# A change to a kernel

A Trainium2 kernel in raw Bass. Each change is traced through the code before it is run; then its result is given, and at the end why.

## The inputs

From the reference program:

~~~python
D_MODEL = 1024
BATCH = 1
SEQ = 128
DEPTH = 4
DEC_BATCH = 1
DEC_SEQ = 512
PAST_LEN = 128
GRID_W = 64
N_MIXERS = 3
N_HEADS = 16
N_KV_HEADS = 4
HEAD_DIM = D_MODEL // N_HEADS
Q_PER_KV = N_HEADS // N_KV_HEADS
QKV_DIM = (N_HEADS + 2 * N_KV_HEADS) * HEAD_DIM
WINDOW = 128
BLOCK = 128
ROPE_THETA = 10000.0
POOL_WINDOWS = (2, 4, 8, 16)
N_POOL_GROUPS = 4
POOL_GROUP_DIM = D_MODEL // N_POOL_GROUPS
N_FFT_GROUPS = 4
FFT_GROUP_DIM = D_MODEL // N_FFT_GROUPS
D_FF = ((8 * D_MODEL // 3 + 127) // 128) * 128
CONV_W = 3
EPS = 1e-6
NEG_INF = -1e30
N_ATTN_LAYERS = (DEPTH + 2) // 3
N_POOL_LAYERS = (DEPTH + 1) // 3
N_FFT_LAYERS = DEPTH // 3
kernel_name = 'hybrid_diffusion_prefix_trunk_step'
_drawn_inputs = setup_inputs
def setup_inputs(seed: int = 0) -> dict:
    key = jax.random.key(seed)
    ks = jax.random.split(key, 24)
    def nrm(k, shape, scale=1.0):
        return jax.random.normal(k, shape, jnp.float32) * scale
    cache_shape = (DEC_BATCH, N_ATTN_LAYERS, PAST_LEN, N_KV_HEADS, HEAD_DIM)
    return {
        'x_prompt': nrm(ks[0], (BATCH, SEQ, D_MODEL)),
        'x_sample': nrm(ks[1], (DEC_BATCH, DEC_SEQ, D_MODEL)),
        'cache_k': nrm(ks[2], cache_shape),
        'cache_v': nrm(ks[3], cache_shape),
        'c': nrm(ks[4], (DEC_BATCH, D_MODEL)),
        'c_ctx': nrm(ks[5], (D_MODEL,)),
        'norm_mix': 1.0 + nrm(ks[6], (DEPTH, D_MODEL), 0.1),
        'norm_ffn': 1.0 + nrm(ks[7], (DEPTH, D_MODEL), 0.1),
        'ada_w': nrm(ks[8], (DEPTH, D_MODEL, 6 * D_MODEL), 0.5 * D_MODEL ** -0.5),
        'ada_b': nrm(ks[9], (DEPTH, 6 * D_MODEL), 0.02),
        'attn_w_qkv': nrm(ks[10], (N_ATTN_LAYERS, D_MODEL, QKV_DIM), D_MODEL ** -0.5),
        'attn_q_norm': 1.0 + nrm(ks[11], (N_ATTN_LAYERS, HEAD_DIM), 0.1),
        'attn_k_norm': 1.0 + nrm(ks[12], (N_ATTN_LAYERS, HEAD_DIM), 0.1),
        'attn_sink': nrm(ks[13], (N_ATTN_LAYERS, N_HEADS)),
        'attn_w_o': nrm(ks[14], (N_ATTN_LAYERS, N_HEADS * HEAD_DIM, D_MODEL), (N_HEADS * HEAD_DIM) ** -0.5),
        'pool_w': nrm(ks[15], (N_POOL_LAYERS, N_POOL_GROUPS, POOL_GROUP_DIM, POOL_GROUP_DIM), POOL_GROUP_DIM ** -0.5),
        'pool_scale': 1.0 + nrm(ks[16], (N_POOL_LAYERS, D_MODEL), 0.1),
        'fnet_w': nrm(ks[17], (N_FFT_LAYERS, D_MODEL, D_MODEL), D_MODEL ** -0.5),
        'ffn_w_in': nrm(ks[18], (DEPTH, D_MODEL, 2 * D_FF), D_MODEL ** -0.5),
        'ffn_conv_w': nrm(ks[19], (DEPTH, CONV_W, 2 * D_FF), CONV_W ** -0.5),
        'ffn_conv_b': nrm(ks[20], (DEPTH, 2 * D_FF), 0.02),
        'ffn_w_out': nrm(ks[21], (DEPTH, D_FF, D_MODEL), D_FF ** -0.5),
    }
def setup_inputs(seed=0):
    import zlib
    import numpy as np
    out = dict(_drawn_inputs(seed))
    spreads = {}
    factors = {'cache_k': 3.174, 'attn_q_norm': 8.0, 'attn_sink': 8.0, 'ffn_conv_b': 5.079}
    for name, (base, spread) in spreads.items():
        noise = np.random.default_rng([zlib.crc32(name.encode()), seed]).standard_normal(out[name].shape)
        drawn = base * np.exp(spread * noise) if base else spread * noise
        out[name] = __import__('jax').numpy.asarray(drawn.astype(out[name].dtype))
    for name, factor in factors.items():
        out[name] = (out[name] * factor).astype(out[name].dtype)
    return out
~~~

## The kernel

This version passes the check below. Parts that the changes do not touch are left out, as marked.

~~~python
from contextlib import ExitStack
import numpy as np
import concourse.bass as bass
from concourse import mybir
F32 = mybir.dt.float32
F32R = mybir.dt.float32r
ALU = mybir.AluOpType
ACT = mybir.ActivationFunctionType
P = 128
D = 1024
KT = D // P
LAT, CTX = 512, 128
LAT0, CTX0 = 1, 514
NT = 644
NH = NT // 2
DEPTH = 4
KINDS = ("attn", "pool", "fnet", "attn")
HD = 64
NHEADS = 16
FF = 2816
FT = FF // P
HALF = FT // 2
AW = 256
NCH = 6 * D // AW
CT = AW // P
EPS = 1e-6
NEG = -1e30
POOL_PAD = 8
POOL_W = 672
# ... lines 30 to 34 left out
SH0 = NT - 2
UNIT0 = [sum(MIX_UNITS[k] + FFN_UNITS for k in KINDS[:i]) for i in range(DEPTH + 1)]
SQ0 = [sum(2 * KT + (10 if k == "attn" else 0) for k in KINDS[:i]) for i in range(DEPTH)]
RMS0 = [sum(2 + (10 if k == "attn" else 0) for k in KINDS[:i]) for i in range(DEPTH)]
# ... lines 39 to 41 left out
        self.eng, self.sem, self.n, self.off = eng, sem, 0, 0
    def link(self, ins):
        self.n += 1
        ins.then_inc(self.sem, 1)
        self.eng.wait_ge(self.sem, self.n + self.off)
# ... lines 47 to 51 left out
def build(nc, t):
    with ExitStack() as ctx:
        def sb(name, shape, dt=F32, stack=None):
            return (stack or ctx).enter_context(nc.sbuf_tensor(name, shape, dt))
        def sem(name):
            return ctx.enter_context(nc.semaphore(name))
# ... lines 58 to 72 left out
        pool_gate = sb("pool_gate", [P, KT, 2])
        conv = sb("conv", [P, DEPTH * 2 * FT, 4])
# ... lines 75 to 91 stand in the diff
            gate_act = sb("gate_act", [P, NT], F32, a)
            prod = sb("prod", [P, NT], F32, a)
            scaled = [sb(f"scaled{s}", [P, NT], F32, a) for s in range(2)]
        tmp_store = sb("tmp_store", [P, 6 * (NT + 12)])
# ... lines 96 to 98 left out
        with ExitStack() as a:
            qkv = sb("qkv", [P, 12, NT], F32, a)
            v_tok = sb("v_tok", [P, 5, 256], F32, a)
            ck = sb("ck", [P, 2, P], F32, a)
            cv = sb("cv", [P, 256], F32, a)
            rope_cos = sb("rope_cos", [P, LAT], F32, a)
# ... lines 105 to 111 stand in the diff
        with ExitStack() as a:
# ... lines 113 to 122 left out
            tab_raw = sb("tab_raw", [P, 10, 512], F32, a)
# ... lines 124 to 130 stand in the diff
        raw_in = [sem(f"raw_in{s}") for s in range(2)]
# ... lines 132 to 135 left out
        setup_done = sem("setup_done")
        sq_made = sem("sq_made")
# ... lines 138 to 143 stand in the diff
        conv_init = sem("conv_init")
        rms_made = sem("rms_made")
        rstd_made = sem("rstd_made")
# ... lines 147 to 159 left out
        qk_ready = sem("qk_ready")
# ... lines 161 to 170 left out
        ol_made = sem("ol_made")
# ... lines 172 to 175 left out
        tabl_made = sem("tabl_made")
# ... lines 177 to 179 left out
        out_sent = sem("out_sent")
# ... lines 181 to 185 left out
        def rms_base(layer, second):
            return RMS0[layer] + (1 + (10 if KINDS[layer] == "attn" else 0) if second else 0)
# ... lines 188 to 191 left out
        def halves(ap):
            return ap.rearrange("p (a b) -> p a b", a=2)
# ... lines 194 to 196 left out
        for layer, kind in enumerate(KINDS):
# ... lines 198 to 205 left out
            for half in range(2):
                units += [(KT, t["w_in"], (2 * layer + half) * 2 * HALF + n) for n in range(2 * HALF)]
# ... lines 208 to 214 stand in the diff
        N_SETUP = 5 + 2 * len(PADS)
        STAGE_IN = (5, 6, 6, 11)
        TOKEN_BLOCKS = [LAT0 + P * n for n in range(LAT // P)] + [CTX0]
        KEYS = ((128, 384), (0, 384), (0, 384), (0, 256), (128, 256))
        BLOCKS = ((1, 2, 3), (0, 1, 2, 3), (0, 1, 2, 3), (0, 1, 3), (1,))
        WORK = [(nb, tile) for nb in range(5) for tile in range(KT)]
        block = ctx.enter_context(nc.Block())
        @block.sync
        def _(sp):
            def load_unit(u, par, k, src):
                if not isinstance(u, int) or u >= 2:
                    sp.wait_ge(lo_made, u - 1)
                sp.dma_start(w_raw[par][:, 0:k, :], src).then_inc(raw_in[par], 16)
# ... lines 228 to 231 left out
            def load_chunk(c, par, src):
                if not isinstance(c, int) or c >= 2:
                    sp.wait_ge(ada_mm, c - 1)
                sp.dma_start(ada_w[par][:], src).then_inc(ada_in[par], 16)
# ... lines 236 to 244 left out
            sp.dma_start(x[:], t["x"]).then_inc(x_in, 16)
            for c in range(2, FIRST_CHUNKS):
                load_chunk(c, c % 2, chunk_rows(c))
            for layer, kind in enumerate(KINDS):
                u0 = UNIT0[layer]
                if layer:
                    load_units(u0, 2)
                    sp.wait_ge(unit_done, u0)
                a = layer // 3
                if kind == "attn":
                    for dst, src in ((rope_cos[:], t["rope_cos"]), (rope_sin[:], t["rope_sin"]),
                                     (band[:], t["band"]), (ck[:], t["cache_k"][a]), (cv[:], t["cache_v"][a])):
                        sp.dma_start(dst, src).then_inc(stage_in, 16)
                elif kind == "pool":
                    sp.dma_start(inv_count[:], t["inv_count"]).then_inc(stage_in, 16)
                else:
                    for n in range(2):
                        sp.dma_start(tab_raw[:, 5 * n:5 * n + 5, :],
                                     t["dft"][5 * n:5 * n + 5].rearrange("k p c -> p k c")).then_inc(tab_in[n], 16)
                    sp.wait_ge(tabl_made, 1)
                    sp.dma_start(tab_raw[:, 0, :], t["dft"][10]).then_inc(tab_in[0], 16)
                for n in range(MIX_UNITS[kind]):
                    if n >= 2:
                        load_units(u0 + n, 1)
                    if layer == 0 and FIRST_CHUNKS + n < NCH:
                        load_chunk(FIRST_CHUNKS + n, n % 2, chunk_rows(FIRST_CHUNKS + n))
# ... lines 271 to 278 stand in the diff
                    c0 = NCH * (layer + 1) + half * NCH // 2
                    with sp.Fori(0, HALF // 2) as i:
# ... lines 281 to 293 left out
            for o in range(KT):
                wait_taken(sp, UNIT0[DEPTH] - KT + o)
                sp.dma_start(t["y"][:, o, :], x[:, o, :]).then_inc(out_sent, 16)
            sp.wait_ge(out_sent, 16 * (4 + KT))
        @block.gpsimd
        def _(pool):
            pool.memset(ones[:], 1.0).then_inc(setup_done, 1)
            pool.memset(eps[:], EPS).then_inc(setup_done, 1)
            pool.sem_inc(conv_done, 2)
            pool.sem_inc(prod_made, 1)
            pool.sem_inc(fl_made, 1)
            for s in range(2):
                pool.memset(u_pad[s][:], 0.0).then_inc(setup_done, 1)
            pool.memset(rstd[:, SH0:NT], 1.0).then_inc(setup_done, 1)
            for hx in (h_hi, h_lo):
                for a0, n in PADS:
                    pool.memset(hx[:, :, a0:a0 + n].bitcast(F32), 0.0).then_inc(setup_done, 1)
            for layer in range(DEPTH):
                for second in (False, True):
                    m = 2 * layer + second
                    for kk in range(1, KT):
                        pool.wait_ge(sq_made, sq_base(layer, second) + kk + 1)
                        if kk > 1:
                            pool.wait_ge(sq_added, (KT - 1) * m + kk - 1)
# ... lines 318 to 328 stand in the diff
                    for n, (w, b) in enumerate(((w_hi, b_hi), (w_hi, b_lo), (w_lo, b_hi))):
                        for hf in range(2):
                            mm = pe.matmul(ps[:, 2 * par + hf, 0:NH], w[par][:, kk, :],
                                           b[:, hf * NH:(hf + 1) * NH],
                                           start=(kk == 0 and n == 0), stop=(kk == k - 1 and n == 2))
                mm.then_inc(unit_done, 1)
            def h_tiles(kk):
# ... lines 336 to 338 left out
            def unit_pair(u, layer, second):
# ... lines 340 to 343 left out
                for kk in range(KT):
                    pe.wait_ge(hl_made, KT * (2 * layer + second) + kk + 1)
                    for s in range(2):
                        for n, (w, b) in enumerate(((w_hi, h_hi), (w_hi, h_lo), (w_lo, h_hi))):
                            for hf in range(2):
                                mm = pe.matmul(ps[:, 2 * s + hf, 0:NH], w[s][:, kk, :],
                                               b[:, kk, hf * NH:(hf + 1) * NH],
                                               start=(kk == 0 and n == 0), stop=(kk == KT - 1 and n == 2))
                        if kk == KT - 1:
# ... lines 353 to 374 stand in the diff
                    pe.wait_ge(ada_row, c)
                for r in range(2):
                    for j in range(4):
                        mm = pe.matmul(ps[32 * j:32 * j + 32, ADA_ROWS, 0:AW], cond_act[:, 4 * r + j, :],
                                       ada_w[par][:, 4 * r + j, :], start=(r == 0), stop=(r == 1),
                                       skip_group_check=True)
                mm.then_inc(ada_mm, 1)
            def ada_turn(c):
# ... lines 383 to 388 left out
                mm.then_inc(ada_col, 1)
            pe.wait_ge(const_in, 16 * len(CONSTS))
            pe.wait_ge(setup_done, N_SETUP)
# ... lines 392 to 397 left out
            for layer, kind in enumerate(KINDS):
                u0 = UNIT0[layer]
                def first_layers_chunk(n):
# ... lines 401 to 403 left out
                    if layer == 0 and n and c - 1 < NCH:
# ... lines 405 to 434 stand in the diff
                        nb, tile = WORK[w - w0]
# ... lines 436 to 448 stand in the diff
                            mm.then_inc(s_done, 1)
                    def turn(w):
# ... lines 451 to 456 stand in the diff
                                mm = pe.transpose(ps[:, 4 + hd, b * P:(b + 1) * P],
                                                  prob[w % 2][hd][:, b * P:(b + 1) * P], ident[:])
                            mm.then_inc(t_done, 1)
                    def values(w):
                        nb, tile = WORK[w - w0]
                        ga = tile // 4
                        if w - w0 >= 2:
                            pe.wait_ge(ol_made, w - 1)
# ... lines 465 to 472 left out
                        mm.then_inc(o_done, 1)
# ... lines 474 to 480 left out
                    pe.wait_ge(ol_made, 40 * (a + 1))
# ... lines 482 to 487 left out
                elif kind == "pool":
                    for n in range(KT):
                        g = n // 2
                        def ready(kk):
                            pe.wait_ge(hl_made, KT * 2 * layer + 2 * g + kk + 1)
# ... lines 493 to 499 stand in the diff
                            if tb == 0:
                                pe.wait_ge(hl_made, KT * 2 * layer + 2 * g + 2)
                            if tb == 4:
                                pe.wait_ge(ftl_made, 7 * g + 1)
                            elif g:
                                pe.wait_ge(ftl_made, 7 * (g - 1) + (5 if tb == 0 else tb + 1))
                            at = TOKEN_BLOCKS[tb]
# ... lines 507 to 515 stand in the diff
                                pe.wait_ge(ftl_made, 7 * (g - 1) + 5 + c + 1)
                            for tb in range(5):
                                latent = tb < 4
                                out = ps[:, 2 * c, :] if latent else ps[:, 2 * c + 1, 0:CTX]
                                for part in range(2):
# ... lines 521 to 527 stand in the diff
                                                       stop=(tb in (3, 4) and part == 1 and n == 2))
                            mm.then_inc(ft_mm, 1)
# ... lines 530 to 533 left out
                for half in range(2):
                    ub = u0 + MIX_UNITS[kind] + half * (2 * HALF + KT)
                    c0 = NCH * (layer + 1) + half * NCH // 2
# ... lines 537 to 568 left out
        def _(act):
            def split_hi(u, par, k, turn):
                if not isinstance(u, int) or u >= 2:
                    act.wait_ge(unit_done, u - 1)
                act.wait_ge(raw_in[par], turn * 16 + 16)
                act.activation(w_hi[par][:, 0:k, :], w_raw[par][:, 0:k, :], ACT.Copy).then_inc(hi_made, 1)
# ... lines 575 to 577 left out
            def square_free(layer, second, kk):
                m = 2 * layer + second
# ... lines 580 to 586 stand in the diff
                    act.wait_ge(sq_added, (KT - 1) * m)
                    if second and KINDS[layer] == "attn":
                        act.wait_ge(heads_summed, 10 * (layer // 3 + 1))
            def square(kk, src):
                dst = sq_sum if kk == 0 else sq[kk % 2]
                act.activation(dst[:], src, ACT.Square).then_inc(sq_made, 1)
            def square_tile(layer, second, kk):
                if layer == 0 and not second:
                    act.wait_ge(x_in, 16)
                else:
# ... lines 597 to 608 stand in the diff
                shift = 24 if second else 0
                md = mods[layer % 2]
                if not explicit(layer, second):
                    act.wait_ge(gain_made, m + 1)
                    act.activation(h_hi[:, :, SH0:NT], md[:, shift:shift + KT, :], ACT.Copy)
                    for kk in range(KT):
                        for at, n, cnd in STREAMS:
# ... lines 616 to 624 stand in the diff
                    if pooling and kk >= 2:
                        act.wait_ge(pool_made, kk - 1)
                    for at, n, cnd in STREAMS:
# ... lines 628 to 647 left out
            act.wait_ge(setup_done, N_SETUP)
# ... lines 649 to 653 left out
            for layer, kind in enumerate(KINDS):
                u0 = UNIT0[layer]
                norm(layer, False)
                if kind == "attn":
                    a = layer // 3
# ... lines 659 to 678 stand in the diff
                        ga, r = tile // 4, tile % 4
                        lo, hi = KEYS[nb]
                        hi = 512 if nb < 4 else hi
                        for hd in range(2):
# ... lines 683 to 685 left out
                            act.activation(prob[w % 2][hd][:, lo:hi], prob[w % 2][hd][:, lo:hi], ACT.Exp,
                                           bias=st[:, 1:2], scale=HD ** -0.5, accum_out=st[:, 2:3])
                            act.activation(st[:, 3:4], sink[:, a, head:head + 1], ACT.Exp,
                                           bias=st[:, 1:2]).then_inc(exp_made, 1)
# ... lines 690 to 698 left out
                    def out_hi(w):
                        nb, tile = WORK[w - w0]
                        act.wait_ge(o_done, w + 1)
                        act.activation(h_hi[:, tile, TOKEN_BLOCKS[nb]:TOKEN_BLOCKS[nb] + P],
                                       ps[:, 6 + w % 2, 0:P], ACT.Copy).then_inc(oh_made, 1)
                    for w in range(w0, w0 + 42):
                        if w < w0 + 40:
                            exps(w)
                        if w - w0 >= 2:
                            out_hi(w - 2)
                        if 1 <= w - w0 <= 40:
                            turned(w - 1)
                if kind == "fnet":
                    for g in range(4):
                        for tb in range(5):
                            act.wait_ge(ft_mm, 7 * g + tb + 1)
                            act.activation(ab_hi[:, tb, :], ps[:, 4 + tb % 4, :], ACT.Copy).then_inc(fth_made, 1)
                        for c in range(2):
                            act.wait_ge(ft_mm, 7 * g + 5 + c + 1)
                            act.activation(h_hi[:, 2 * g + c, LAT0:LAT0 + LAT], ps[:, 2 * c, :], ACT.Copy)
# ... lines 719 to 724 left out
                def up_step(u, par, half_u, pair, v, k_next):
                    isint = isinstance(v, int)
                    split_hi(u + 2, par, k_next, half_u + 1)
                    act.wait_ge(taken[par], half_u + 1)
# ... lines 729 to 778 left out
        def _(dve):
# ... lines 780 to 787 left out
            def ada_copy(c):
# ... lines 789 to 791 left out
                dve.tensor_copy(ada_rows[:], ps[:, ADA_ROWS, 0:AW]).then_inc(ada_row, 1)
            def ada_add(c, layer, tile):
                dve.wait_ge(ada_col, c + 1)
                cols = ps[:, ADA_COLS, 0:2 * CT].rearrange("p (n c) -> p n c", c=2)
                if isinstance(tile, int):
                    sl = slice(tile, tile + CT)
                    dve.tensor_tensor(mods[layer % 2][:, sl, :], cols, ada_bias[:, layer, sl, :],
                                      ALU.add).then_inc(ada_done, 1)
# ... lines 800 to 805 stand in the diff
                base = KT * m
# ... lines 807 to 809 left out
                dve.scalar_tensor_tensor(gain_now[:], md[:, sc:sc + KT, :], 1.0,
                                         gains[:, layer, int(second), :, :], ALU.add, ALU.mult).then_inc(gain_made, 1)
# ... lines 812 to 817 left out
                if not explicit(layer, second):
                    for kk in range(KT):
                        dve.wait_ge(hh_made, base + kk + 1)
                        if kk == 0:
                            dve.tensor_tensor(h_lo[:, :, SH0:NT], md[:, shift:shift + KT, :],
                                              h_hi[:, :, SH0:NT].bitcast(F32), ALU.subtract)
                        for at, n, cnd in STREAMS:
                            op = dve.scalar_tensor_tensor(h_lo[:, kk, at:at + n], x[:, kk, at:at + n],
                                                          gain_now[:, kk, cnd:cnd + 1],
# ... lines 827 to 835 stand in the diff
                def scaled(kk):
# ... lines 837 to 893 left out
            def update(u, par, o, gate):
# ... lines 895 to 904 left out
                op.then_inc(taken[par], 1)
# ... lines 906 to 914 left out
            for layer, kind in enumerate(KINDS):
                u0 = UNIT0[layer]
                if kind == "pool":
                    dve.wait_ge(unit_done, u0)
                    for s in range(2):
# ... lines 920 to 969 stand in the diff
                        ga, r = tile // 4, tile % 4
                        lo, hi = KEYS[nb]
                        hi = 512 if nb < 4 else hi
                        if w - w0 >= 2:
                            dve.wait_ge(t_done, 2 * (w - 1))
                        for hd in range(2):
# ... lines 976 to 982 left out
                            dve.tensor_scalar(st[:, 1:2], st[:, 0:1], -(HD ** -0.5), neg_sink[:, a, head:head + 1],
                                              ALU.mult, ALU.min).then_inc(max_made, 1)
                    def normed(w):
# ... lines 986 to 992 left out
                        for hd in range(2):
                            dve.tensor_scalar(prob[w % 2][hd][:, lo:hi], prob[w % 2][hd][:, lo:hi],
                                              st[:, hd, 5:6], None, ALU.mult).then_inc(p_ready, 1)
# ... lines 996 to 1096 left out
def shape_constants():
# ... lines 1098 to 1109 left out
    inv = np.zeros((4, POOL_W - 2 * POOL_PAD), f)
    for g, w in enumerate(WINDOWS):
        for n, at in ((LAT, POOL_LAT), (CTX, POOL_CTX)):
            tt = np.arange(n)
            count = np.clip(tt + w - w // 2, 0, n) - np.clip(tt - w // 2, 0, n)
# ... lines 1115 to 1125 stand in the diff
    pick = np.zeros((P, 2), f)
    for j in range(4):
        pick[32 * j, 0] = pick[32 * j + 1, 1] = 1.0
# ... lines 1129 to 1135 stand in the diff
        out = np.zeros((P, KT, NT), np.float32)
        for rows, at in ((lat, LAT0), (ctx_rows, CTX0)):
            out[:, :, at:at + len(rows)] = rows.T.reshape(KT, P, len(rows)).transpose(1, 0, 2)
# ... lines 1139 to 1151 left out
    cond[:, :, 0] = i["c"][0].reshape(KT, P).T
# ... lines 1153 to 1159 stand in the diff
    conv = column(conv)[:, :, :, pairs].transpose(0, 1, 3, 2).reshape(P, DEPTH * 2 * FT, 4)
    head_gain = np.stack([np.tile(i["attn_q_norm"], (1, 2)), np.tile(i["attn_k_norm"], (1, 2))], -1)
    ck = i["cache_k"][0].reshape(2, P, 2, P).transpose(0, 3, 2, 1)
# ... lines 1163 to 1198 left out
~~~

## The check

Each version is built for the chip and then run in the instruction-level simulator with its race detector on. The run must end, and the outputs must be finite and agree with the reference within bounds. A version can fail by a data race, a semaphore race, a deadlock, NaN or inf, wrong values, a read of memory that it has not written, or a refusal by the build. The simulator fills memory that was never written with NaN and refuses most reads of bytes that still belong to an earlier tile.

## Change 1, to the kernel above

~~~diff
--- before.py
+++ after.py
@@ -75,17 +75,20 @@
         head_gain = sb("head_gain", [P, 2, 2])
         sink = sb("sink", [P, 2, NHEADS])
         neg_sink = sb("neg_sink", [P, 2, NHEADS])
-        ones = sb("ones", [P, P])
-        ones_head = sb("ones_head", [P, P])
+        ones = sb("ones", [P, 1])
+        two_heads = sb("two_heads", [P, 2])
         ident = sb("ident", [P, P])
         pick = sb("pick", [P, 2])
         eps = sb("eps", [P, 1])
         u_pad = [sb(f"u_pad{s}", [P, NT + 2]) for s in range(2)]
         rstd = sb("rstd", [P, NT])
+        rms = sb("rms", [P, 5, 2])
+        inv_rms = sb("inv_rms", [P, 5, 2])
         with ExitStack() as a:
             sq = [sb(f"sq{s}", [P, NT], F32, a) for s in range(2)]
             sq_sum = sb("sq_sum", [P, NT], F32, a)
-            rms = sb("rms", [P, NT], F32, a)
+            inv_wide = sb("inv_wide", [P, 5, P], F32, a)
+            sb("unused", [P, NT - 5 * P], F32, a)
             xn = [sb(f"xn{s}", [P, NT], F32, a) for s in range(2)]
         with ExitStack() as a:
             conv_out = [sb(f"conv_out{s}", [P, NT], F32, a) for s in range(2)]
@@ -105,7 +108,6 @@
             rope_sin = sb("rope_sin", [P, LAT], F32, a)
             band = sb("band", [P, 512], F32, a)
             swapped = sb("swapped", [P, LAT], F32, a)
-            head_rstd = sb("head_rstd", [P, NT], F32, a)
             prob = [[sb(f"prob{s}{hd}", [P, 512], F32, a) for hd in range(2)] for s in range(2)]
             probT = [[sb(f"probT{s}{hd}", [P, 512], F32, a) for hd in range(2)] for s in range(2)]
             stat = sb("stat", [P, 2, 2, 8], F32, a)
@@ -124,7 +126,9 @@
         stage_store = sb("stage_store", [P, 64 * 256 + 64])
         assert stage_store is not None and tmp_store is not None
         ps = ctx.enter_context(nc.psum_tensor("ps", [P, 8, 512], F32))
-        SSQ, ADA_ROWS, ADA_COLS = 4, 6, 7
+        INV_LAT, INV_CTX, ADA_ROWS, ADA_COLS = 4, 5, 6, 7
+        SUMS = slice(256, 266)
+        Q0, K0, V0 = 4, 2, 0
         const_in = sem("const_in")
         x_in = sem("x_in")
         stage_in = sem("stage_in")
@@ -138,6 +142,10 @@
         sq_added = sem("sq_added")
         sum_done = sem("sum_done")
         heads_summed = sem("heads_summed")
+        inv_made = sem("inv_made")
+        inv_small = sem("inv_small")
+        inv_turned = sem("inv_turned")
+        qk_normed = sem("qk_normed")
         gain_made = sem("gain_made")
         qkv_out = sem("qkv_out")
         u_padded = sem("u_padded")
@@ -208,7 +216,7 @@
                 units += [(HALF, t["w_out"], (2 * layer + half) * KT + n) for n in range(KT)]
         assert len(units) == UNIT0[DEPTH]
         CONSTS = ((cond, "cond"), (ada_bias, "ada_bias"), (gains, "gains"), (pool_scale, "pool_scale"),
-                  (pick, "pick"), (ones_head, "ones_head"), (ident, "ident"), (conv, "conv"),
+                  (pick, "pick"), (two_heads, "two_heads"), (ident, "ident"), (conv, "conv"),
                   (head_gain, "head_gain"), (sink, "sink"))
         JOINED = ((LAT0, CTX0 - LAT0, 0), (CTX0, CTX, 1))
         PADS = ((0, LAT0), (LAT0 + LAT, 1), (CTX0 + CTX, NT - CTX0 - CTX))
@@ -271,8 +279,8 @@
                 if kind == "attn":
                     sp.wait_ge(qk_ready, 10 * (a + 1))
                     sp.wait_ge(qkv_out, 12 * (a + 1))
-                    sp.dma_start(t["new_k"][a], qkv[:, 8:10, CTX0:CTX0 + CTX]).then_inc(out_sent, 16)
-                    sp.dma_start(t["new_v"][a], qkv[:, 10:12, CTX0:CTX0 + CTX]).then_inc(out_sent, 16)
+                    sp.dma_start(t["new_k"][a], qkv[:, K0:K0 + 2, CTX0:CTX0 + CTX]).then_inc(out_sent, 16)
+                    sp.dma_start(t["new_v"][a], qkv[:, V0:V0 + 2, CTX0:CTX0 + CTX]).then_inc(out_sent, 16)
                 for half in range(2):
                     ub = u0 + MIX_UNITS[kind] + half * (2 * HALF + KT)
                     up_row = (2 * layer + half) * 2 * HALF
@@ -318,11 +326,13 @@
                         pool.tensor_tensor(sq_sum[:], sq_sum[:], sq[kk % 2][:], ALU.add).then_inc(sq_added, 1)
         @block.tensor
         def _(pe):
-            def unit(u, par, k, rhs, ready=None, prior=None):
+            def unit(u, par, k, rhs, ready=None, prior=None, middle=None):
                 pe.wait_ge(lo_made, u + 1)
                 if prior is None or not isinstance(prior, int) or prior > 0:
                     pe.wait_ge(taken[par], prior)
                 for kk in range(k):
+                    if middle and kk == k // 2:
+                        middle()
                     if ready:
                         ready(kk)
                     b_hi, b_lo = rhs(kk)
@@ -353,22 +363,36 @@
                             mm.then_inc(unit_done, 1)
                     if kk == KT // 2:
                         sum_squares(layer, second)
+                turn_back(rms_base(layer, second))
+            def block_sums(src, sel, cols):
+                for tb in range(5):
+                    at = TOKEN_BLOCKS[tb]
+                    c0 = SUMS.start + 2 * tb
+                    mm = pe.matmul(ps[:, INV_CTX, c0:c0 + cols], src[:, at:at + P], sel, start=True, stop=True)
+                return mm
+            def turn_back(r):
+                pe.wait_ge(inv_made, r + 1)
+                for tb in range(5):
+                    out = ps[:, INV_LAT, tb * P:(tb + 1) * P] if tb < 4 else ps[:, INV_CTX, 0:P]
+                    mm = pe.transpose(out, inv_wide[:, tb, :], ident[:])
+                mm.then_inc(inv_turned, 1)
             def sum_squares(layer, second):
                 m = 2 * layer + second
                 pe.wait_ge(sq_added, (KT - 1) * (m + 1))
                 if m:
-                    pe.wait_ge(rms_made, rms_base(layer, second))
-                for hf in range(2):
-                    mm = pe.matmul(ps[:, SSQ + hf, 0:NH], ones[:], sq_sum[:, hf * NH:(hf + 1) * NH],
-                                   start=True, stop=True)
-                mm.then_inc(sum_done, 1)
-            def sum_heads(layer, n):
-                pe.wait_ge(sq_made, SQ0[layer] + KT + n + 1)
-                pe.wait_ge(rms_made, RMS0[layer] + 1 + n)
-                for hf in range(2):
-                    mm = pe.matmul(ps[:, SSQ + hf, 0:NH], ones_head[:], sq[n % 2][:, hf * NH:(hf + 1) * NH],
-                                   start=True, stop=True)
-                mm.then_inc(heads_summed, 1)
+                    pe.wait_ge(rstd_made, m)
+                if second and KINDS[layer] == "attn":
+                    pe.wait_ge(ol_made, 40 * (layer // 3 + 1))
+                block_sums(sq_sum, ones[:], 1).then_inc(sum_done, 1)
+            def sum_heads(layer, i):
+                a = layer // 3
+                pe.wait_ge(sq_made, SQ0[layer] + KT + i + 1)
+                pe.wait_ge(rstd_made, 2 * layer + 1)
+                if i:
+                    pe.wait_ge(qk_normed, 10 * a + i)
+                block_sums(sq[i % 2], two_heads[:], 2).then_inc(heads_summed, 1)
+            def turn_heads(layer, i):
+                turn_back(RMS0[layer] + 1 + i)
             def ada_multiply(c, par, turn):
                 pe.wait_ge(ada_in[par], turn * 16 + 16)
                 if not isinstance(c, int) or c >= 1:
@@ -405,30 +429,33 @@
                         ada_turn(c - 1)
                 if explicit(layer, False):
                     sum_squares(layer, False)
+                    turn_back(rms_base(layer, False))
                 if kind == "attn":
                     a = layer // 3
                     unit_pair(u0, layer, False)
                     first_layers_chunk(0)
                     for n in range(1, 12):
                         if n >= 2:
-                            unit(u0 + n, n % 2, KT, h_tiles, None, (u0 + n) // 2)
+                            unit(u0 + n, n % 2, KT, h_tiles, None, (u0 + n) // 2,
+                                 (lambda: sum_heads(layer, n - 3)) if n >= 3 else None)
                         first_layers_chunk(n)
-                        if n <= 10:
-                            sum_heads(layer, n - 1)
-                    pe.wait_ge(qkv_out, 12 * (a + 1))
+                        if n >= 3:
+                            turn_heads(layer, n - 3)
                     if layer == 0:
                         ada_turn(FIRST_CHUNKS + 11)
                         pe.wait_ge(ada_done, FIRST_CHUNKS + 12)
+                    sum_heads(layer, 9)
                     for v in range(2):
                         if v or a:
                             pe.wait_ge(v_ready, 2 * a + v)
                         for tb in range(5):
                             at = TOKEN_BLOCKS[tb]
                             mm = pe.transpose(ps[:, 6 + tb // 4, (tb % 4) * P:(tb % 4 + 1) * P],
-                                              qkv[:, 10 + v, at:at + P], ident[:])
+                                              qkv[:, V0 + v, at:at + P], ident[:])
                         mm.then_inc(v_turned, 1)
+                        if v == 0:
+                            turn_heads(layer, 9)
                     pe.wait_ge(v_ready, 2 * (a + 1))
-                    pe.wait_ge(qk_ready, 10 * (a + 1))
                     pe.wait_ge(stage_in, 16 * STAGE_IN[layer])
                     w0 = 40 * a
                     def scores(w):
@@ -436,13 +463,14 @@
                         ga = tile // 4
                         if w - w0 >= 2:
                             pe.wait_ge(max_made, 2 * (w - 1))
+                        pe.wait_ge(qk_ready, 10 * a + tile + 3)
                         for hd in range(2):
                             rows = slice(HD * hd, HD * hd + HD)
-                            q = qkv[rows, tile, TOKEN_BLOCKS[nb]:TOKEN_BLOCKS[nb] + P]
+                            q = qkv[rows, Q0 + tile, TOKEN_BLOCKS[nb]:TOKEN_BLOCKS[nb] + P]
                             out = ps[:, 2 * (w % 2) + hd, :]
                             lo, hi = KEYS[nb]
                             first = TOKEN_BLOCKS[nb] + lo - P
-                            mm = pe.matmul(out[:, lo:hi], q, qkv[rows, 8 + ga, first:first + hi - lo],
+                            mm = pe.matmul(out[:, lo:hi], q, qkv[rows, K0 + ga, first:first + hi - lo],
                                            start=True, stop=True)
                             if nb < 4:
                                 mm = pe.matmul(out[:, 384:512], q, ck[rows, ga, :], start=True, stop=True)
@@ -451,6 +479,8 @@
                         nb, _ = WORK[w - w0]
                         for hd in range(2):
                             pe.wait_ge(p_ready, 2 * w + hd + 1)
+                            if w == w0:
+                                pe.wait_ge(qk_normed, 10 * (a + 1))
                             if w - w0 >= 1:
                                 pe.wait_ge(pt_made, 2 * (w - 1) + hd + 1)
                             for b in BLOCKS[nb]:
@@ -493,7 +523,7 @@
                         unit(u0 + n, n % 2, 2, lambda kk: (h_hi[:, 2 * g + kk, :], h_lo[:, 2 * g + kk, :]),
                              ready, (u0 + n) // 2)
                 else:
-                    pe.wait_ge(tabl_made, 11)
+                    pe.wait_ge(tabl_made, 2)
                     for g in range(4):
                         for tb in range(5):
                             e = 7 * g + tb
@@ -507,9 +537,10 @@
                             for kk in range(2):
                                 for n, (hx, tab) in enumerate(((h_hi, tab_hi), (h_hi, tab_lo), (h_lo, tab_hi))):
                                     mm = pe.matmul(ps[:, 4 + tb % 4, :], hx[:, 2 * g + kk, at:at + P],
-                                                   tab[:, 8 + kk, :], start=(kk == 0 and n == 0),
+                                                   tab[:, kk, :], start=(kk == 0 and n == 0),
                                                    stop=(kk == 1 and n == 2))
                             mm.then_inc(ft_mm, 1)
+                        pe.wait_ge(tabl_made, 11)
                         pe.wait_ge(ftl_made, 7 * g + 5)
                         for c in range(2):
                             if g:
@@ -521,7 +552,7 @@
                                     col = part * 256 + c * P
                                     for n, (ab, tab) in enumerate(((ab_hi, tab_hi), (ab_hi, tab_lo),
                                                                    (ab_lo, tab_hi))):
-                                        rhs = (tab[:, 4 * part + tb, :] if latent
+                                        rhs = (tab[:, 2 + 4 * part + tb, :] if latent
                                                else tab[:, 10, part * P:part * P + P])
                                         mm = pe.matmul(out, ab[:, tb, col:col + P], rhs,
                                                        start=(tb in (0, 4) and part == 0 and n == 0),
@@ -580,7 +611,6 @@
                 if kk == 0:
                     if m:
                         act.wait_ge(sum_done, m)
-                        act.wait_ge(rstd_made, rms_base(layer, second))
                 elif kk >= 3:
                     act.wait_ge(sq_added, (KT - 1) * m + kk - 2)
                 elif m:
@@ -597,12 +627,13 @@
                     wait_taken(act, last_update(layer, second, kk))
                 square_free(layer, second, kk)
                 square(kk, x[:, kk, :])
-            def root(i, done, used, scale):
+            def root(i, done, used, scale, cols):
                 act.wait_ge(done, used)
                 if i:
-                    act.wait_ge(rstd_made, i)
-                act.activation(halves(rms[:]), ps[:, SSQ:SSQ + 2, 0:NH], ACT.Sqrt, bias=eps[:, 0:1],
-                               scale=scale).then_inc(rms_made, 1)
+                    act.wait_ge(inv_made, i)
+                act.activation(rms[:, :, 0:cols],
+                               ps[:, INV_CTX, SUMS].rearrange("p (b c) -> p b c", c=2)[:, :, 0:cols], ACT.Sqrt,
+                               bias=eps[:, 0:1], scale=scale).then_inc(rms_made, 1)
             def norm(layer, second):
                 m = 2 * layer + second
                 r = rms_base(layer, second)
@@ -616,9 +647,9 @@
                             op = act.activation(h_hi[:, kk, at:at + n], x[:, kk, at:at + n], ACT.Identity,
                                                 scale=gain_now[:, kk, cnd:cnd + 1])
                         op.then_inc(hh_made, 1)
-                    root(r, sum_done, m + 1, 1.0 / D)
+                    root(r, sum_done, m + 1, 1.0 / D, 1)
                     return
-                root(r, sum_done, m + 1, 1.0 / D)
+                root(r, sum_done, m + 1, 1.0 / D, 1)
                 for kk in range(KT):
                     act.wait_ge(xn_made, KT * (layer - 1) + kk + 1)
                     pooling = KINDS[layer] == "pool" and not second
@@ -659,20 +690,22 @@
                     for n in range(12):
                         split_next(u0 + n)
                         wait_taken(act, u0 + n)
-                        if 2 <= n < 10:
-                            act.wait_ge(heads_summed, 10 * a + n - 1)
-                        elif n < 2 and layer:
+                        i = n - K0
+                        if i >= 2:
+                            act.wait_ge(heads_summed, 10 * a + i - 1)
+                        elif i >= 0 and layer:
                             act.wait_ge(sq_added, (KT - 1) * (2 * layer + 1))
                         for at, nn, cnd in JOINED:
                             src, bias = scaled[n % 2][:, at:at + nn], scaled[n % 2][:, SH0 + cnd:SH0 + cnd + 1]
-                            if n < 10:
-                                op = act.activation(sq[n % 2][:, at:at + nn], src, ACT.Square, bias=bias)
+                            if i >= 0:
+                                op = act.activation(sq[i % 2][:, at:at + nn], src, ACT.Square, bias=bias)
                                 if cnd:
                                     op.then_inc(sq_made, 1)
                             op = act.activation(qkv[:, n, at:at + nn], src, ACT.Identity, bias=bias)
                         op.then_inc(qkv_out, 1)
-                        if 1 <= n <= 10:
-                            root(RMS0[layer] + n, heads_summed, 10 * a + n, 1.0 / HD)
+                        if i >= 1:
+                            root(RMS0[layer] + i, heads_summed, 10 * a + i, 1.0 / HD, 2)
+                    root(RMS0[layer] + 10, heads_summed, 10 * (a + 1), 1.0 / HD, 2)
                     w0 = 40 * a
                     def exps(w):
                         nb, tile = WORK[w - w0]
@@ -800,6 +833,15 @@
                 else:
                     dve.tensor_tensor(mods[layer % 2][:, bass.ds(tile, CT), :], cols,
                                       ada_bias[:, layer, bass.ds(tile, CT), :], ALU.add).then_inc(ada_done, 1)
+            def invert(r, cols):
+                dve.wait_ge(rms_made, r + 1)
+                if r:
+                    dve.wait_ge(inv_turned, r)
+                dve.reciprocal(inv_rms[:, :, 0:cols], rms[:, :, 0:cols]).then_inc(inv_small, 1)
+                dve.wait_ge(inv_small, r + 1)
+                dve.tensor_copy(inv_wide[:].rearrange("p b (c n) -> p b c n", c=cols),
+                                inv_rms[:, :, 0:cols].unsqueeze(3).broadcast_to((P, 5, cols, P // cols))
+                                ).then_inc(inv_made, 1)
             def norm(layer, second):
                 m = 2 * layer + second
                 r = rms_base(layer, second)
@@ -827,9 +869,11 @@
                                                           h_hi[:, kk, at:at + n].bitcast(F32),
                                                           ALU.mult, ALU.subtract)
                         op.then_inc(hl_made, 1)
-                dve.wait_ge(rms_made, r + 1)
-                dve.reciprocal(rstd[:, 0:SH0], rms[:, 0:SH0]).then_inc(rstd_made, 1)
-                dve.wait_ge(rstd_made, r + 1)
+                invert(r, 1)
+                dve.wait_ge(inv_turned, r + 1)
+                dve.tensor_copy(rstd[:, LAT0:LAT0 + LAT], ps[:, INV_LAT, :])
+                dve.tensor_copy(rstd[:, CTX0:CTX0 + CTX], ps[:, INV_CTX, 0:CTX]).then_inc(rstd_made, 1)
+                dve.wait_ge(rstd_made, m + 1)
                 if not explicit(layer, second):
                     return
                 pooling = KINDS[layer] == "pool" and not second
@@ -920,50 +964,59 @@
                         dve.memset(hp[s][:, 0:POOL_LAT], 0.0)
                         dve.memset(hp[s][:, POOL_LAT + LAT:POOL_CTX], 0.0)
                         own.link(dve.memset(hp[s][:, POOL_CTX + CTX:POOL_W], 0.0))
-                if kind == "fnet":
-                    for n in range(11):
+                def split_tables(rows):
+                    for n in rows:
                         dve.wait_ge(tabh_made, n + 1)
                         dve.tensor_tensor(tab_lo[:, n, :], tab_raw[:, n % 10, :], tab_hi[:, n, :].bitcast(F32),
                                           ALU.subtract).then_inc(tabl_made, 1)
+                if kind == "fnet":
+                    split_tables(range(2))
                 norm(layer, False)
+                if kind == "fnet":
+                    split_tables(range(2, 11))
                 gate = pool_gate if kind == "pool" else mods[layer % 2][:, 16:16 + KT, :]
                 if kind == "attn":
                     a = layer // 3
                     r0 = RMS0[layer] + 1
                     dve.wait_ge(stage_in, 16 * STAGE_IN[layer])
-                    def rotate(n):
-                        dve.wait_ge(rms_made, r0 + n + 1)
-                        dve.reciprocal(head_rstd[:], rms[:]).then_inc(rstd_made, 1)
-                        dve.wait_ge(rstd_made, r0 + n + 1)
+                    def rotate(i):
+                        n = K0 + i
+                        dve.wait_ge(inv_turned, r0 + i + 1)
                         dve.wait_ge(qkv_out, 12 * a + n + 1)
-                        both = slice(LAT0, CTX0 + CTX)
-                        own.link(dve.scalar_tensor_tensor(qkv[:, n, both], qkv[:, n, both],
-                                                          head_gain[:, a, n // 8:n // 8 + 1], head_rstd[:, both],
-                                                          ALU.mult, ALU.mult))
                         lat = qkv[:, n, LAT0:LAT0 + LAT]
+                        which = 0 if n >= Q0 else 1
+                        for tokens, inv in ((lat, ps[:, INV_LAT, :]),
+                                            (qkv[:, n, CTX0:CTX0 + CTX], ps[:, INV_CTX, 0:CTX])):
+                            op = dve.scalar_tensor_tensor(tokens, tokens, head_gain[:, a, which:which + 1], inv,
+                                                          ALU.mult, ALU.mult)
+                        op.then_inc(qk_normed, 1)
+                        dve.wait_ge(qk_normed, 10 * a + i + 1)
                         own.link(dve.stream_shuffle(swapped[:], lat, [(p + 16) % 32 for p in range(32)]))
                         own.link(dve.tensor_tensor(swapped[:], swapped[:], rope_sin[:], ALU.mult))
                         own.link(dve.tensor_tensor(lat, lat, rope_cos[:], ALU.mult))
                         dve.tensor_tensor(lat, lat, swapped[:], ALU.add).then_inc(qk_ready, 1)
-                        dve.wait_ge(qk_ready, 10 * a + n + 1)
                     for n in range(12):
                         if n >= 2:
                             dve.wait_ge(qkv_out, 12 * a + n - 1)
+                        if n >= 3:
+                            invert(r0 + n - 3, 2)
                         rescale(u0 + n, n % 2)
                         split_next(u0 + n)
                         if layer == 0:
                             ada_copy(FIRST_CHUNKS + n)
                             if n:
                                 ada_add(FIRST_CHUNKS + n - 1, 0, CT * (FIRST_CHUNKS + n - 1))
-                        if 1 <= n <= 10:
-                            rotate(n - 1)
+                        if n >= 3:
+                            rotate(n - 3)
                     if layer == 0:
                         ada_add(FIRST_CHUNKS + 11, 0, CT * (FIRST_CHUNKS + 11))
+                    invert(r0 + 9, 2)
                     for v in range(2):
                         dve.wait_ge(v_turned, 2 * a + v + 1)
                         dve.tensor_copy(v_tok[:, 0:4, v * P:(v + 1) * P],
                                         ps[:, 6, :].rearrange("p (b c) -> p b c", b=4))
                         dve.tensor_copy(v_tok[:, 4, v * P:(v + 1) * P], ps[:, 7, 0:P]).then_inc(v_ready, 1)
+                    rotate(9)
                     w0 = 40 * a
                     def masked(w):
                         nb, tile = WORK[w - w0]
@@ -1115,11 +1168,11 @@
             inv[g, at - POOL_PAD:at - POOL_PAD + n] = 1.0 / count
     dft = np.zeros((11, P, 512), f)
     ang = 2 * np.pi * ((tok[:, None] * tok[None]) % LAT) / LAT
-    dft[0:4] = (np.cos(ang) / np.sqrt(LAT * 256.0)).reshape(4, P, LAT)
-    dft[4:8] = (-np.sin(ang) / np.sqrt(LAT * 256.0)).reshape(4, P, LAT)
+    dft[2:6] = (np.cos(ang) / np.sqrt(LAT * 256.0)).reshape(4, P, LAT)
+    dft[6:10] = (-np.sin(ang) / np.sqrt(LAT * 256.0)).reshape(4, P, LAT)
     ch = np.arange(256)
     ang = 2 * np.pi * ((ch[:, None] * ch[None]) % 256) / 256
-    dft[8:10] = np.concatenate([np.cos(ang), np.sin(ang)], 1).reshape(2, P, 512)
+    dft[0:2] = np.concatenate([np.cos(ang), np.sin(ang)], 1).reshape(2, P, 512)
     ang = 2 * np.pi * ((p[:, None] * p[None]) % CTX) / CTX
     dft[10, :, 0:128] = np.cos(ang) / np.sqrt(CTX * 256.0)
     dft[10, :, 128:256] = -np.sin(ang) / np.sqrt(CTX * 256.0)
@@ -1129,7 +1182,7 @@
     return {
         "rope_cos": np.cos(angle).astype(f), "rope_sin": (sign * np.sin(angle)).astype(f), "band": band,
         "inv_count": np.broadcast_to(inv, (P,) + inv.shape), "dft": dft, "pick": pick,
-        "ones_head": (p[:, None] // HD == p[None] // HD).astype(f), "ident": np.eye(P, dtype=f),
+        "two_heads": (p[:, None] // HD == np.arange(2)[None]).astype(f), "ident": np.eye(P, dtype=f),
     }
 def lay_out(i):
     def token_columns(lat, ctx_rows):
@@ -1153,7 +1206,7 @@
     cond[:, :, 1] = i["c_ctx"].reshape(KT, P).T
     heads = [8 * (tl // 4) + 4 * hd + tl % 4 for tl in range(KT) for hd in range(2)]
     qcols = np.concatenate([np.arange(HD * h, HD * h + HD) for h in heads])
-    cols = np.concatenate([qcols, np.arange(D, D + 512)])
+    cols = np.concatenate([np.arange(D + 256, D + 512), np.arange(D, D + 256), qcols])
     pairs = [n for j in range(FT) for n in (j, FT + j)]
     w_in = unit_rows(i["ffn_w_in"], KT).reshape(DEPTH, 2 * FT, P, KT * P)[:, pairs].reshape(-1, P, KT * P)
     conv = np.concatenate([i["ffn_conv_w"], i["ffn_conv_b"][:, None]], 1)
~~~

### Trace

1. Hunks, in order.
 - Buffers: `ones` becomes [P,1], `two_heads` is [P,2], `rms` and `inv_rms` are [P,5,2], and `inv_wide` is [P,5,P] with a 16-byte filler. `head_rstd` goes.
 - Constants: `INV_LAT`=4, `INV_CTX`=5, `SUMS`=256:266, `Q0`=4, `K0`=2, `V0`=0. New semaphores: `inv_made`, `inv_small`, `inv_turned`, `qk_normed`.
 - SP: `CONSTS` loads `two_heads`; the k/v output slices are renumbered.
 - PE: `unit` gains `middle`. `block_sums`, `turn_back` and `turn_heads` are new. The waits in `sum_squares` and `sum_heads` change, as do the attention loop, the `scores`/turn waits and the fnet table rows.
 - ACT: the `rstd_made` wait goes from `square_free`; `root` reads bank 5; the attention loop uses `i = n - K0`.
 - DVE: `invert` is new, the norm tail copies from PSUM, tables split in two parts, and `rotate` and the attention loop are reordered.
 - Host: dft rows and QKV column order change.

2. Space. `inv_wide` takes 5·128·4 = 2560 bytes and the filler (644−640)·4 = 16, together 2576 = 644·4, the old `rms` slot. `ones` and `ones_head` shrink and `head_rstd` disappears. No growth problem arises.

3. Operands of `block_sums`. The stationary operand is `src[:, at:at+P]`, 128 by 128, and the moving one is [P,1] or [P,2]. The output is `ps[:, 5, c0:c0+cols]` in fp32, with c0 = 256, 258, ..., 264. Each matmul is its own group with `start=True`. The Trainium skill's PSUM page says such a matmul clears only written-bits, not data, and nothing accumulates afterwards, so five disjoint column sets in one bank keep their values. With `cols=1`, `root` reads only `[:, :, 0:1]`, so the unwritten odd columns stay unread.

4. Operands of `turn_back`. `inv_wide[:, tb, :]` is [token, 128] and its transpose is [128, token]. For cols=2 the split `(c n)` gives columns 0–63 head 0 and 64–127 head 1, which matches `two_heads` (p // 64). Four blocks fill bank 4, exactly 512 columns; the fifth goes to bank 5, 0:128. `rotate` gives `scalar_tensor_tensor` one PSUM input and one SBUF tensor, which is legal on VectorE.

5. Could bank 5 be read by ACT or DVE while PE writes it? `sum_heads(i)` waits `qk_normed >= 10a+i`, so DVE has finished `rotate(i-1)`'s PSUM reads. ACT's `root` read precedes `rms_made`, then `invert`, then `inv_made`, on which `turn_back` waits. For i=0 the wait is `rstd_made >= 2*layer+1`, after the norm's two copies. The chain is ordered by semaphores at every link.

6. Attention also uses banks 4 and 5 for transposed probabilities. At `w == w0`, PE waits `qk_normed >= 10*(a+1)`, closing against `rotate(9)`. In the other direction, `sum_squares` of the second norm waits `ol_made >= 40*(layer//3+1)`. Both are closed.

7. The norm in layer 0, m=0, r=0. ACT's `root(0)` waits `sum_done >= 1` and raises `rms_made` to 1. DVE `invert(0,1)` waits `rms_made >= 1` and raises `inv_small` to 1 and `inv_made` to 1. PE `turn_back(0)` sits after the unit pair; it needs `inv_made >= 1` and raises `inv_turned` to 1. DVE copies and `rstd_made` reaches 1. DVE's `hl_made` increments come before `invert`, so the pair is not blocked by it. This part runs.

8. Attention loop, layer 0 (a=0, u0=0, RMS0=0, r0=1), trips 0 to 2. DVE: `rescale(0)`, `rescale(1)`, then at n=2 a wait for `qkv_out >= 1` and `rescale(2)`. ACT n=0,1: i=−2,−1, no squares and no root. ACT n=2: i=0 gives the square into `sq[0]`, with no root since `if i >= 1`. `rms_made` stays 1 after all three.

9. Trip n=3, PE. `unit(3, ..., middle=sum_heads(0))` stops at kk=4 for `sq_made >= 8+0+1 = 9`, which ACT n=2 supplies, and for `rstd_made >= 1`. `heads_summed` reaches 1, the unit ends and `unit_done` rises. PE may then reach `turn_heads(0)`, i.e. `turn_back(1)`, waiting `inv_made >= 2`.

10. Trip n=3, DVE. The order is `dve.wait_ge(qkv_out, 2)`, then `invert(r0 + n - 3, 2)` = `invert(1, 2)`, and only then `rescale(u0 + n, n % 2)`. `invert(1)` begins with `dve.wait_ge(rms_made, r + 1)`, i.e. `rms_made >= 2`. Question: which instruction raises it to 2?

11. Trip n=3, ACT. The only candidate is `root(RMS0[layer] + i, ...)` with i = 3−2 = 1. It stands at the end of the trip, after `wait_taken(act, u0 + n)` = `wait_taken(act, 3)` and after the activations reading `scaled[1]`. That content for n=3 is made by DVE's `rescale(3, 1)`, the step behind `invert(1)`.

12. Might `wait_taken(3)` be weaker than "rescale 3 finished"? Its body is left out. Its printed uses fix the meaning: SP sends `x[:, o, :]` right after `wait_taken(sp, UNIT0[DEPTH] - KT + o)`, so it must mean that unit's own result is stored; and `up_step` waits `taken[par] >= half_u + 1`. `update` on DVE increments `taken[par]`. `rescale`'s body is also left out, but the double-buffer wait `qkv_out >= 12*a + n - 1` at DVE trip n shows that `scaled[n%2]` is written at trip n and read by ACT trip n. So ACT needs rescale 3.

13. Resulting cycle: DVE holds at `rms_made >= 2` before `rescale(3)`; ACT holds for `taken` of unit 3 before `root(1)`; PE waits for `inv_made >= 2` or earlier. No other `rms_made` increment exists. Before the change, `rotate(n-1)` and its `rms_made` wait followed `rescale(u0+n)`, so ACT trip n could reach its root. The same pairing recurs at the last trip: `invert(r0+8)` at n=11 needs the root with i=9 at ACT n=11.

14. Remaining places. Host columns put v first, then k, then q, matching V0, K0, Q0. `which` is 0 for q and 1 for k, as in `head_gain`. `scores` waits `qk_ready >= 10a+tile+3`, the q tile being rotation index tile+2, and both k tiles come earlier. The dft rows agree: 0:2 channels, 2:6 cosine, 6:10 sine, with `2 + 4*part + tb`. Row 10's reload over `tab_raw` slot 0 still waits `tabl_made >= 1`. None of these fails.

15. Weighing. The cycle of step 13 lies on every schedule, in the first attention layer, before any output. No build refusal or earlier race was found. The forecast is a hang: ACT and DVE wait on each other at trip 3.

Verdict before the run: it deadlocks (chance of passing: 5 in 100).

### Result

The version read memory that it had not written, or went out of bounds.

~~~text
RuntimeError: Attempt to read data for sbuf tensor rstd (id: 38) accessed memory that's partially uninitialized
~~~

## Trying a fix

The message says that a read of `rstd` met bytes never written. The old reciprocal filled `rstd[:, 0:SH0]`, columns 0 to 641, and Pool's memset fills 642 and 643. The two new copies write 1 to 512 and 514 to 641, so columns 0 and 513 stay unwritten. The reader is likely left-out `rescale`, over all NT columns. A repair can give both gaps a finite value before any read; widening Pool's memset does so in one place, keeps `N_SETUP`, and precedes the copies through PE's `setup_done` wait. The read stopped the run before the separate cycle of step 13 could show. That also needs mending: here `invert(r0 + n - 3, 2)` goes behind `rescale(u0 + n, n % 2)`, on which ACT's root of that trip depends.

~~~diff
--- before.py
+++ after.py
@@ -313,5 +313,5 @@
             for s in range(2):
                 pool.memset(u_pad[s][:], 0.0).then_inc(setup_done, 1)
-            pool.memset(rstd[:, SH0:NT], 1.0).then_inc(setup_done, 1)
+            pool.memset(rstd[:], 1.0).then_inc(setup_done, 1)
             for hx in (h_hi, h_lo):
                 for a0, n in PADS:
@@ -999,6 +999,4 @@
                         if n >= 2:
                             dve.wait_ge(qkv_out, 12 * a + n - 1)
-                        if n >= 3:
-                            invert(r0 + n - 3, 2)
                         rescale(u0 + n, n % 2)
                         split_next(u0 + n)
@@ -1008,4 +1006,5 @@
                                 ada_add(FIRST_CHUNKS + n - 1, 0, CT * (FIRST_CHUNKS + n - 1))
                         if n >= 3:
+                            invert(r0 + n - 3, 2)
                             rotate(n - 3)
                     if layer == 0:
~~~

All 644 columns start at 1.0, and the copies leave 0 and 513 alone; the zeroed pads of `h_hi` and `h_lo` should keep those products zero. Trip n now runs rescale, ACT's root, `invert`, PE's `turn_heads`, then `rotate`, with no edge back to that rescale. No semaphore total or space changes. The remaining risk is a race or collision in left-out lines, or in the new use of banks 4 and 5, that the early stop hid. Chance of passing: 69 in 100.

The patched version failed with a data race.

~~~text
RaceCondition: Single-core race (core 0)
READ(tab_raw) without proper synchronization with prior op WRITE(ab_hi) which is Activation instruction #951, but this READ is only synchronized with Activation instructions through #948.
Prior Instruction I-14097 : ACT Activation wait:S[ft_mm]>=3 out=[dt.float32r@ab_hi_set+1024:[[2560, 128], [1, 512]]] in=[dt.float32@ps_set+3072:[[4096, 128], [1, 512]], 0, 1, 0] func=ActivationFunctionType.Copy  update:S[fth_made]++1
Current Instruction I-18819 : DVE TensorTensor wait:S[tabh_made]>=3 out=[dt.float32r@tab_lo_set+1024:[[5632, 128], [1, 512]]] in=[dt.float32@tab_raw_set+1024:[[5120, 128], [1, 512]], dt.float32@tab_hi_set+1024:[[5632, 128], [1, 512]]] op=AluOpType.subtract  update:S[tabl_made]++1
~~~

### A second try, on top of the first

The uninitialised read is gone and the run reached the fnet layer, so a fault hidden by the first message now shows. DVE's table split reads `tab_raw` row 2 at offset 1024 while ACT's `ab_hi[:, 2, :]` copy, ordered only by `ft_mm` >= 3, may already write it. The message thereby shows `ab_hi` overlapping `tab_raw`. Formerly PE waited `tabl_made` 11 before the first product, which also held ACT back; the change lowered that wait to 2 and moved `split_tables(range(2, 11))` behind the norm. A repair must order ACT's writes after all splits. Row 0 is reused for table 10, so even `tb` 0 needs 11. Putting the wait on ACT keeps PE's early start; restoring PE's wait would undo it.

~~~diff
--- before.py
+++ after.py
@@ -743,4 +743,5 @@
                             turned(w - 1)
                 if kind == "fnet":
+                    act.wait_ge(tabl_made, 11)
                     for g in range(4):
                         for tb in range(5):
~~~

ACT now starts `ab_hi` only after DVE has read every row, row 10 in slot 0 included; DVE's `ab_lo` follows its own splits and `fth_made`. A cycle would need ACT to make some `tabh_made` after this wait; ACT instruction 948 just before the three copies suggests that the tables are converted earlier. PE can fill banks 4 to 7 meanwhile, and its fifth block waits on `ftl_made`, as before. The last attention layer remains unproved. Chance of passing: 80 in 100.

The patched version passed the check.

The pass confirms that the last patch cures the race by ordering ACT's copies behind all eleven splits; PE's early start stays, but ACT gives up starting `ab_hi` while later tables are split. Moving `invert` behind `rescale` gives up only an inversion that, by the cycle of step 13, could never have run, and no run tested that hunk alone. That all eleven splits must come first, as the second try says, rests on `ab_hi` starting where `tab_raw` does, which no printed line shows; the message shows only that block 2 overlaps row 2. The reader `rescale` remains a guess at left-out lines. The pass bears out the early table conversion, since a conversion on ACT behind its new wait would have hung the run. The patched version was not run on a chip.

## Why change 1 failed

The deciding rule of the first fault is the checker's, shown by its message: most reads, this one of `rstd` among them, may not touch unwritten bytes. Before the change the reciprocal over `0:SH0` wrote columns 0 and 513 of `rstd`. In the patched version the memset's 1.0 stays in them, as far as the printed lines show.

The second fault falls under another rule: engines run unsynchronized, as the Trainium skill's overview page states, so a write over bytes that another engine still reads needs a semaphore chain from that read. PE's single wait for 11 had supplied that chain through `ft_mm`. The old place of the splits, before DVE's norm, supplied a second chain through PE's `hl_made` waits, if the left-out explicit norm raises `hl_made` on DVE as the printed branch does. The change took away both.

On a chip the pad columns would hold leftover bytes. The pads of `h_hi` and `h_lo` are zeroed, so finite leftovers would give zero products, while NaN or inf would not; whether that reaches a token rests on unprinted lines.

The trace in hindsight. Step 7 went wrong. It passed over the norm tail with "DVE copies and `rstd_made` reaches 1" and closed with "This part runs", assuming that two token copies replace a reciprocal over `0:SH0`. `PADS` lists the same two columns that were lost, and `JOINED`, with `CTX0 - LAT0` = 513 columns from column 1, printed the need for column 513.

The cycle of steps 10 to 13 agrees with the printed lines, but it comes after the first reads of `rstd`, so step 15 was wrong to forecast it as the first fault met. No run shows it: the first try moved `invert` behind `rescale` in the same patch that filled `rstd`. In the patched version trip 3 can proceed, because `rescale(3)` no longer stands behind the root that needs it.

Step 14 closed the tables with "None of these fails". It checked the row numbers and SP's reload, but not what PE's lowered wait and the move of nine splits behind the norm had ordered for ACT. The second run showed the race. That `ab_hi` shares bytes with `tab_raw` could not be read from the printed buffer lines, but the wait going from 11 to 2 was in the diff, and asking which engines leaned on it would have raised the question.

To carry over. When one full-width write is replaced by writes of token ranges, subtract the new ranges and the setup memsets from the old range, and check each remaining pad column against the readers' widths. When a wait is lowered, or the work that it counts is moved later, list every engine that was ordered through it.
